# A change to a kernel

A Trainium2 kernel in raw Bass. Each change is traced through the code before it is run; then its result is given, and at the end why.

## The inputs

From the reference program:

~~~python
D_MODEL = 2048
BATCH = 1
SEQ = 256
DEPTH = 1
GRID_W = 64
CTX_LEN = 256
N_MOD = 6
RMS_EPS = 1e-6
RWKV_HEAD = 64
RWKV_DIM = D_MODEL
RWKV_HEADS = RWKV_DIM // RWKV_HEAD
N_DIR = 2
DECAY_LORA = 96
ICLR_LORA = 96
GATE_LORA = 256
LNX_EPS = 64e-5
GMLP_DIM = D_MODEL // 2
CHUNK = 128
GMLP_GROUPS = 8
GMLP_GROUP_CH = GMLP_DIM // GMLP_GROUPS
LN_EPS = 1e-5
D_FF = 5632
OFF_K = RWKV_DIM
OFF_V = 2 * RWKV_DIM
OFF_DEC = 3 * RWKV_DIM
OFF_ICLR = OFF_DEC + N_DIR * DECAY_LORA
OFF_GATE = OFF_ICLR + N_DIR * ICLR_LORA
RWKV_COLS = OFF_GATE + GATE_LORA
OFF_GATES = RWKV_COLS + 2 * GMLP_DIM
IN_COLS = OFF_GATES + 2 * D_MODEL
kernel_name = "hybrid_rwkv7_chunkmlp_convffn_dit_layer"
~~~

The reference program's inputs, by name, type and shape:

~~~text
x: float32 [1, 256, 2048]
c: float32 [1, 2048]
ctx: float32 [1, 256, 2048]
c_ctx: float32 [2048]
w_mod: float32 [1, 2048, 12288]
b_mod: float32 [1, 12288]
g_pre1: float32 [1, 2048]
g_post1: float32 [1, 2048]
g_pre2: float32 [1, 2048]
g_post2: float32 [1, 2048]
w_in: float32 [1, 2048, 12928]
conv_rwkv: float32 [1, 3, 6784]
w0: float32 [1, 2, 2048]
w_decay_up: float32 [1, 2, 96, 2048]
a0: float32 [1, 2, 2048]
w_iclr_up: float32 [1, 2, 96, 2048]
w_gate_up: float32 [1, 256, 2048]
k_k: float32 [1, 2048]
k_a: float32 [1, 2048]
r_k: float32 [1, 32, 64]
lnx_g: float32 [1, 2048]
lnx_b: float32 [1, 2048]
ln_v_g: float32 [1, 1024]
ln_v_b: float32 [1, 1024]
w_spatial: float32 [1, 8, 128, 128]
b_spatial: float32 [1, 8, 128]
w_proj_a: float32 [1, 2048, 2048]
w_proj_b: float32 [1, 1024, 2048]
w_out: float32 [1, 2048, 2048]
w_up: float32 [1, 2048, 11264]
conv_ffn: float32 [1, 3, 3, 11264]
w_down: float32 [1, 5632, 2048]
~~~

## The kernel

This version passes the check below. Parts that the changes do not touch are left out, as marked.

~~~python
from contextlib import ExitStack
import numpy as np
# ... lines 3 to 8 stand in the diff
D = 2048
KT = D // P
T = 256
TT = 512
HEAD = 64
C = 64
NCH = TT // C
PAIRS = D // P
LORA = 96
G = 1024
GG = G // P
FF = 5632
FT = FF // P
GRID = 64
ROWS = T // GRID
NMOD = 6 * KT
REG = KT * P
LEVELS = 6
# ... lines 27 to 36 left out
PK, PR, PV, PW0, PA0, PKK, PKA, PRK, PLG, PLB, PHW0, PHA0, PHKA, POKA = 0, 3, 6, 9, 11, 13, 14, 15, 16, 17, 18, 20, 22, 23
NPAR = 18
NPARX = 24
# ... lines 40 to 45 stand in the diff
        if name == phase:
            return total
        total = [a + b for a, b in zip(total, n)]
    raise ValueError(phase)
def layer_kernel(nc, io):
    ctx = ExitStack()
    with ctx:
        def sb(name, *shape):
            return ctx.enter_context(nc.sbuf_tensor(name, list(shape), F32))
        def bank(name):
# ... lines 56 to 64 stand in the diff
        score_mask = sb("score_mask", P, 2, P)
        off_mask = sb("off_mask", P, 2, LEVELS, C)
        eye2 = sb("eye2", P, C)
        scan_mask = sb("scan_mask", P, TT)
        modT = sb("modT", P, NMOD, 2)
# ... lines 70 to 84 left out
        rstd = sb("rstd", P, TT)
        gcol = sb("gcol", P, KT, 2)
        used = [0]
        def view(*shape):
            n = int(np.prod(shape))
            v = arena[:, used[0]:used[0] + n]
            used[0] += n
            assert used[0] <= ARENA, used
            if len(shape) == 1:
                return v
            names = "abcd"[:len(shape)]
            return v.rearrange("p (" + " ".join(names) + ") -> p " + " ".join(names),
                               **{k: s for k, s in zip(names, shape)})
# ... lines 98 to 123 left out
        yd = [view(T) for _ in range(2)]
        mod_sb = arena[:, used[0] - 2 * T:used[0]].rearrange("p (a b) -> p a b", b=P)
        rhs_sb = [view(C) for _ in range(2)]
        ST = [[view(HEAD) for _ in range(2)] for _ in range(2)]
# ... lines 128 to 136 stand in the diff
        bn = view(2, 2, 6)
        mv = view(2, 2)
        vrs = view(2)
# ... lines 140 to 162 stand in the diff
        loaded = [sem(f"region{r}_loaded") for r in range(4)]
        used = [sem(f"region{r}_used") for r in range(4)]
        consts_ld = sem("consts_loaded")
        x_ld = sem("x_loaded")
        seen = sem("waits_seen")
        act_step = sem("scalar_steps")
        dve_step = sem("vector_steps")
# ... lines 170 to 181 left out
        h_rdy = sem("h_latents_ready")
# ... lines 183 to 209 left out
        yr_ld = sem("rwkv_out_reloaded")
# ... lines 211 to 229 left out
        dev_rdy = sem("deviation_ready")
        dev2_rdy = sem("deviation_squares_ready")
# ... lines 232 to 237 stand in the diff
        vc_rdy = sem("gmlp_v_normed")
        gs_ps = sem("gmlp_spatial_done")
        gu_act = sem("gmlp_u_gelu_done")
        yg_rdy = sem("gmlp_out_ready")
        me_act = sem("merge_gates_ready")
        m_rdy = sem("merged_ready")
        o_sb = sem("w_out_copied")
        xr_ld = sem("x_reloaded")
        up_mid = sem("up_centre_tap_done")
        up_cv = sem("up_conv_done")
        up_act = sem("silu_done")
        ff_rdy = sem("ff_ready")
        dn_sb = sem("down_copied")
# ... lines 251 to 253 left out
        out_rdy = sem("output_ready")
        stored = sem("output_stored")
        def product_count(r, phase, k, i, per):
            return i * per + (loads_before(phase)[r] + k + 2)
        K_, R_, W0, A0, SSQ, W1, A1, V_ = range(8)
        SLOT = (K_, R_, V_)
        def item_count(i, n):
# ... lines 261 to 266 stand in the diff
            return v.rearrange("p (c t) -> p c t", t=C)
        class Steps:
            def __init__(self, eng, s):
                self.eng, self.sem, self.base, self.n, self.seen = eng, s, 0, 0, 0
                self.fixed = 0
            def tick(self, ins):
                ins.then_inc(self.sem, 1)
                self.n += 1
                return self.n
            def need(self, n):
                if n > self.seen:
                    self.eng.wait_ge(self.sem, self.base + n)
                    self.seen = n
            def enter(self, i, per):
                self.fixed += self.n
                self.base = i * per + self.fixed
                self.n = self.seen = 0
                self.per = per
            def straight(self):
                self.fixed += self.n
                self.base = self.fixed
                self.n = self.seen = 0
            def leave(self, passes):
                assert self.n == self.per, (self.n, self.per)
                self.fixed += self.per * passes
                self.base = self.fixed
                self.n = self.seen = 0
        def lora_tile(n):
            return lora_act[0:LORA, n] if n < 4 else gate_act[:, n - 4]
        four = [PB[0], PB[1], CH[0], CH[1]]
# ... lines 297 to 304 left out
        def _(sp):
# ... lines 306 to 331 left out
            def body(i, more):
                for k in range(4):
                    load(3, "pair", k, i, 4,
                         io["w_mod"][bass.ds(i * 4 + 32 + k, 1)].rearrange("a p n -> (a p) n"))
                    if k == 0 and more == 2:
                        load_head(0, i + 2)
                    if k == 0 and more >= 1:
                        sp.wait_ge(gb_ps, i + 1)
                        load_lora(i + 1)
                    if k == 0 and more == 2:
                        load_head(1, i + 2)
                if more == 2:
                    load_head(2, i + 2)
# ... lines 345 to 351 left out
            sp.wait_ge(pair_done, PAIRS + 1)
            sp.dma_start(vrow[:], io["lnv"].partition_broadcast(P)).then_inc(late_ld, 16)
            sp.dma_start(bsp[:], io["b_spatial"].partition_broadcast(P)).then_inc(late_ld, 16)
            sp.dma_start(wsp[:], io["w_spatial"]).then_inc(late_ld, 16)
            sp.dma_start(conv_all, io["conv_ffn"]).then_inc(cw_ld, 16)
            sp.wait_ge(yr_stored, 16 * PAIRS)
            sp.dma_start(yr, io["yr"]).then_inc(yr_ld, 16)
# ... lines 359 to 369 left out
            sp.wait_ge(m_rdy, KT + 1)
            sp.dma_start(xT[:], io["xT_all"][:, :, 0:T]).then_inc(xr_ld, 16)
            with sp.Fori(0, FT // 2) as i:
                for r in range(4):
                    load(r, "up", 0, i, 1, io["w_up"][bass.ds(i * 4 + r, 1)].rearrange("a p n -> (a p) n"))
            with sp.Fori(0, KT) as i:
                for r in range(4):
# ... lines 377 to 383 stand in the diff
            mm = nc.tensor.matmul
            def region(r, phase, k, i, per):
                pe.wait_ge(loaded[r], i * (16 * per) + 16 * (loads_before(phase)[r] + k + 1))
            def tile(r, kt, m=P):
                return ring[:, r, kt * m:(kt + 1) * m]
            def small():
                pe.sem_inc(seen, 1)
            for r in range(4):
                pe.sem_inc(used[r], 1)
            pe.sem_inc(proj_ps, 1)
            pe.sem_inc(pair_done, 1)
            pe.sem_inc(rs_rdy, 1)
            pe.sem_inc(kr_cp, 2)
            pe.sem_inc(yr_free, 1)
            def mod_tile(r, psum, n):
# ... lines 399 to 402 left out
                last.then_inc(used[r], 1)
# ... lines 404 to 415 left out
            pe.sem_inc(mod_cp, 1)
            pe.sem_inc(mod_rdy, 1)
            pe.sem_inc(mod_sum, 1)
# ... lines 419 to 473 left out
            def body(i, more):
# ... lines 475 to 487 left out
                for d in range(2):
# ... lines 489 to 508 left out
                    for ch in range(NCH):
                        for h in range(2):
                            rows, orow = slice(64 * h, 64 * h + 64), slice(64 - 64 * h, 128 - 64 * h)
# ... lines 512 to 555 left out
                for s in range(NCH):
                    if more >= 1 and 1 <= s <= 6:
                        project(i + 1, 2, s + 9, s + 10)
                    for d in range(2):
# ... lines 560 to 565 left out
                        for h in range(2):
                            rows, orow = slice(64 * h, 64 * h + 64), slice(64 - 64 * h, 128 - 64 * h)
# ... lines 568 to 612 left out
                mm(Q[0][:, 0:T], blk[:, :], ra, start=True, stop=True).then_inc(mean_ps, 1)
# ... lines 614 to 616 left out
                mm(Q[1][:, 0:T], blk[:, :], rb, start=True, stop=True).then_inc(var_ps, 1)
# ... lines 618 to 629 left out
            for h in range(2):
                for r in range(4):
                    region(r, "gv", h, 0, 0)
                    for k in range(4):
                        kt = 4 * r + k
                        for n in range(2):
# ... lines 636 to 650 stand in the diff
                        last = mm(CH[r % 2][:, n * P:(n + 1) * P], vcur[r % 2][:, n],
# ... lines 652 to 670 stand in the diff
            def add_square(src, first=False, last=False):
                m = mm(Q[0][:, 0:T], ones[:, :], src, start=first, stop=last)
                if last:
# ... lines 674 to 683 stand in the diff
                        add_square(sq[:, bass.ds(i * 4 + r - 1, 1), :].rearrange("p a b -> p (a b)"),
                                   first=first and r == 1)
            out_four(0, True)
            with pe.Fori(1, 4) as i:
                out_four(i, False)
            pe.wait_ge(o_sb, KT + 4)
            add_square(sq[:, KT - 1, :], last=True)
            for kt in range(KT):
                pe.wait_ge(sqt_rdy, kt + 1)
                add_square(sq[:, kt, :], first=kt == 0, last=kt == KT - 1)
            pe.sem_inc(up_cv, 2)
# ... lines 695 to 720 stand in the diff
                        add_square(sqd[1 - q], first=first)
            down_two(0, True)
            with pe.Fori(1, KT // 2) as i:
                down_two(i, False)
            pe.wait_ge(dn_sb, KT + 2)
            add_square(sqd[1], last=True)
        @block.scalar
        def _(act):
            A = Steps(act, act_step)
            f = nc.scalar.activation
            def product(r, phase, k, i, per):
                act.wait_ge(used[r], product_count(r, phase, k, i, per))
# ... lines 733 to 740 left out
            f(x_sq, hT[:], ACT.Square).then_inc(sq_rdy, 1)
            def mod_copy(i):
                product(3, "mod", 0, i, 1)
                act.wait_ge(mod_sum, i + 1)
                f(mod_sb, Q[0][:, :].rearrange("p (a b) -> p a b", b=P), ACT.Copy).then_inc(mod_cp, 1)
# ... lines 746 to 751 left out
            for kt in range(KT):
                f(hT[:, kt, T:TT], hT[:, kt, T:TT], ACT.Identity, scale=gcol[:, kt, 1:2],
                  bias=modT[:, kt, 1:2]).then_inc(hc_rdy, 1)
            for n in range(6):
                m = LORA if n < 4 else P
                product(n % 4, "lora", n // 4, 0, 0)
                f(lora_tile(n), PB[n % 2][0:m, :], ACT.Identity, scale=conv_lora[0:m, n, 1:2]).then_inc(lo_mid, 1)
# ... lines 759 to 797 left out
            def body(i, more):
                act.wait_ge(pair_done, i + 1)
                if more >= 1:
                    fetch(par_a, i + 1)
                act.wait_ge(vt_ps, i + 1)
                for h in range(2):
                    hr = slice(64 * h, 64 * h + 64)
                    last = f(VU[0][hr, :, h], chunks(CH[0][hr, :]), ACT.Copy)
                last.then_inc(vt_sb, 1)
                act.wait_ge(gb_ps, i + 1)
                act.wait_ge(bonv_rdy, i + 1)
                f(gT, CH[1][:, T:2 * T], ACT.Copy).then_inc(g_rdy, 1)
                for d in range(2):
                    for s in range(2):
                        act.wait_ge(xt_ps, i * 4 + 2 * d + s + 1)
                        f(XT[d][:, 4 * s:4 * s + 4], Q[2 * s + 1][:, :].rearrange("p (c n) -> p c n", c=4),
                          ACT.Copy).then_inc(xt_sb, 1)
                if more >= 1:
                    act.wait_ge(x_rdy, i * 2 + 2)
                    centre(i + 1, 1, par_a)
                    inputs(i + 1)
                product(3, "pair", 3, i, 4)
                f(mod_sb, CH[1][:, :].rearrange("p (a b) -> p a b", b=P), ACT.Copy).then_inc(mod_cp, 1)
                for s in range(NCH):
                    act.wait_ge(rhs_ps[1], i * NCH + s + 1)
                    f(rhs_sb[1], CH[1][:, 0:C], ACT.Copy).then_inc(rhs_cp[1], 1)
                    for d in range(2):
                        act.wait_ge(u_ps[d], i * NCH + s + 1)
                        f(VU[d][0:64, chunk_at(d, s), 1], CH[d][0:64, C:2 * C], ACT.Copy, scale=-1.0).then_inc(u_sb[d][1], 1)
                    if s >= 4:
                        for d in range(2):
                            ch = chunk_at(d, s)
                            act.wait_ge(y_ps[d], i * 4 + s - 3)
                            f(yd[d][:, ch * C:(ch + 1) * C], Q[2 * d][:, 0:C], ACT.Copy).then_inc(y_sb[d], 1)
                    if more >= 1 and s == NCH - 2:
                        centre(i + 1, 2, par_a)
                if more == 2:
                    act.wait_ge(x_rdy, i * 2 + 4)
                    fetch(par_ak, i + 2)
                    centre(i + 2, 0, par_ak)
                act.wait_ge(dev_rdy, i + 1)
                f(rb, ra, ACT.Square).then_inc(dev2_rdy, 1)
                act.wait_ge(var_ps, i + 1)
                A.need(A.tick(f(rb, Q[1][:, 0:T], ACT.Ln, scale=1.0 / HEAD, bias=scal[:, 2:3])))
                f(rb, rb, ACT.Exp, scale=-0.5).then_inc(rs_rdy, 1)
            with act.Fori(0, PAIRS - 2) as i:
                A.enter(i, 6)
                body(i, 2)
            A.leave(PAIRS - 2)
# ... lines 847 to 903 stand in the diff
            V = Steps(dve, dve_step)
            tt, ts, stt = nc.vector.tensor_tensor, nc.vector.tensor_scalar, nc.vector.scalar_tensor_tensor
            def product(r, phase, k, i, per):
                dve.wait_ge(used[r], product_count(r, phase, k, i, per))
            def flow(*ins):
                for x in ins:
                    V.need(V.tick(x))
# ... lines 911 to 914 left out
            ts(paramx[:, :, POKA:POKA + 1], params[:, :, PKA:PKA + 1], -0.5, 1.0, ALU.mult, ALU.add).then_inc(par_rdy, 1)
# ... lines 916 to 920 left out
            tt(csilp[:, :, 0:2], csil[:], cvec[:], ALU.mult).then_inc(csil_rdy, 1)
# ... lines 922 to 924 left out
            def mod_add(i):
                dve.wait_ge(mod_sum, i + 2)
                mod_out(Q[2][:, 0:8], i * 4).then_inc(mod_rdy, 1)
# ... lines 928 to 935 left out
            stt(gcol[:], modT[:, KT:2 * KT, :], 1.0, deep(gains[:, 0, :], 2), ALU.add, ALU.mult).then_inc(gcol_rdy, 1)
            dve.wait_ge(gcol_rdy, 1)
            for kt in range(KT):
                ts(hT[:, kt, 0:T], hT[:, kt, 0:T], gcol[:, kt, 0:1], modT[:, kt, 0:1], ALU.mult, ALU.add).then_inc(h_rdy, 1)
# ... lines 940 to 1008 left out
            def body(i, more):
# ... lines 1010 to 1084 left out
                tt(ra, yd[0], yd[1], ALU.add).then_inc(ysum_rdy, 1)
# ... lines 1086 to 1089 left out
                stt(ra, Q[0][:, 0:T], -1.0 / HEAD, ra, ALU.mult, ALU.add).then_inc(dev_rdy, 1)
# ... lines 1091 to 1097 left out
                tt(yr_out, ra, gT, ALU.mult).then_inc(pair_done, 1)
# ... lines 1099 to 1109 left out
            with dve.Fori(0, PAIRS - 2) as i:
                V.enter(i, BODY_STEPS)
                body(i, 2)
            V.leave(PAIRS - 2)
# ... lines 1114 to 1119 stand in the diff
                    m = V.tick(nc.vector.bn_stats(bn[:, n, h, :], vg[:, n, h * 512:(h + 1) * 512]))
            V.need(m)
            for n in range(2):
                nc.vector.bn_aggr(mv[:, n, :], bn[:, n].rearrange("p a b -> p (a b)")).then_inc(gv_st, 1)
            dve.wait_ge(gv_rs, 1)
# ... lines 1125 to 1156 stand in the diff
                m = [0] * KT
                for kt in range(KT + 1):
                    if kt < KT:
                        m[kt] = V.tick(stt(mixT[:, kt, :], mixT[:, kt, :], gcol[:, kt, 0:1], rstd[:, 0:T], ALU.mult, ALU.mult))
                    if kt:
                        V.need(m[kt - 1])
                        tt(out[:, kt - 1, :], xT[:, kt - 1, :], mixT[:, kt - 1, :], ALU.add).then_inc(done, 1)
            dve.wait_ge(xr_ld, 16)
# ... lines 1165 to 1206 stand in the diff
                pool.wait_ge(pair_done, i + 1)
                pool.wait_ge(x_rdy, i * 2 + 2)
                pool.sem_inc(seen, 1)
# ... lines 1210 to 1213 left out
                pool.sem_inc(seen, 1)
                nc.gpsimd.tensor_copy(VU[1][0:64, :, 0], VU[0][0:64, :, 0]).then_inc(vt_low, 1)
                nc.gpsimd.tensor_copy(VU[1][64:128, :, 1], VU[0][64:128, :, 1]).then_inc(vt_all, 1)
                pool.wait_ge(pair_done, i + 2)
                pool.sem_inc(seen, 1)
# ... lines 1219 to 1224 stand in the diff
def columns(v):
    v = v.reshape(v.shape[:-1] + (-1, P))
# ... lines 1227 to 1241 left out
def host_layout(a):
# ... lines 1243 to 1258 left out
    up = np.zeros((PAIRS, P, 6, P), w.dtype)
# ... lines 1260 to 1264 left out
    cv = a["conv_rwkv"][0]
# ... lines 1266 to 1293 left out
def kernel(**inputs):
# ... lines 1295 to 1298 left out
    io = {k: nc.dram_tensor(k + "_dram", v.shape, F32, kind="ExternalInput").ap() for k, v in arrays.items()}
    io["outT"] = nc.dram_tensor("out_dram", (P, KT, T), F32, kind="ExternalOutput").ap()
    io["yr"] = nc.dram_tensor("yr_scratch", (P, KT, T), F32).ap()
# ... lines 1302 to 1305 left out
~~~

## The check

Each version is built for the chip and then run in the instruction-level simulator with its race detector on. The run must end, and the outputs must be finite and agree with the reference within bounds. A version can fail by a data race, a semaphore race, a deadlock, NaN or inf, wrong values, a read of memory that it has not written, or a refusal by the build. The simulator fills memory that was never written with NaN and refuses most reads of bytes that still belong to an earlier tile. The race detector takes semaphore waits and drains, with what follows from them, as order. Queue order serves between TensorE's matmuls and transposes, except in the row-tile case below; on another engine it does not order a compute instruction's write after an earlier compute instruction's read, whatever the distance. It also counts as data races, when nothing orders them, two engines on one PSUM bank and 32-partition quadrant, reads included; two matmuls from different row tiles of one tiling mode into one bank and quadrant; and two Pool instructions in which different Q7 cores both read or both write the same 16 partitions, the cores being counted from each operand's start partition. A wait on an engine's compute instruction covers its earlier compute instructions. Most reads of SBUF or PSUM bytes last written under another tensor's name are refused, padding included.

## Change 1, to the kernel above

~~~diff
--- before.py
+++ after.py
@@ -3,6 +3,7 @@
 import concourse.bass as bass
 from concourse import mybir
 F32 = mybir.dt.float32
+F32R = mybir.dt.float32r
 ALU = mybir.AluOpType
 ACT = mybir.ActivationFunctionType
 P = 128
@@ -40,6 +41,11 @@
 PHASES = [("mod", (8, 8, 8, 8)), ("lora", (2, 2, 1, 1)), ("pair", (PAIRS, PAIRS, PAIRS, 4 * PAIRS)),
           ("gv", (2, 2, 2, 2)), ("gu", (2, 2, 2, 2)), ("merge", (KT,) * 4), ("out", (4,) * 4),
           ("up", (FT // 2,) * 4), ("down", (KT,) * 4)]
+SPLIT = {"gu": 0, "merge": GG, "out": GG + 4 * KT, "up": GG + 5 * KT, "down": GG + 5 * KT + 2 * FT}
+def width(phase, r):
+    if phase == "down":
+        return FT // 4 * P
+    return G if (phase, r) == ("merge", 3) else REG
 def loads_before(phase):
     total = [0, 0, 0, 0]
     for name, n in PHASES:
@@ -56,9 +62,14 @@
             return ctx.enter_context(nc.psum_tensor(name, [P, 512], F32))
         def sem(name):
             return ctx.enter_context(nc.semaphore(name))
+        at_ring = (nc.sbuf_base + 31) // 32 * 32
         ring = sb("ring", P, 4, REG)
+        at_hT = nc.sbuf_base
         hT = sb("hT", P, KT, TT)
+        at_arena = nc.sbuf_base
         arena = sb("arena", P, ARENA)
+        def rounded(name, base, offset, *shape):
+            return nc.alloc_sbuf_tensor_at(name, [P, *shape], F32R, offset=base + 4 * offset)
         ident = sb("ident", P, P)
         ones = sb("ones", P, P)
         blk = sb("blk", P, P)
@@ -128,9 +139,14 @@
         STw = [view(HEAD) for _ in range(2)]
         ra, rb, rc, yr_out = view(T), view(T), view(T), view(T)
         x_sq = arena[:, 8192:8192 + KT * TT].rearrange("p (a b) -> p a b", a=KT)
-        used[0] = 0
-        yg = view(GG, T)
-        vg = view(2, G)
+        def at(offset, *shape):
+            used[0] = offset
+            return view(*shape)
+        xT = at(0, KT, T)
+        yg_hi, yg_lo = at(0, GG, T), view(GG, T)
+        w_hi = at(KT * T, 2, REG)
+        FFA = KT * T + 2 * REG
+        vg = at(FFA, 2, G)
         vrow = view(2, G)
         bsp = view(GG, P)
         wsp = view(GG, P)
@@ -140,23 +156,39 @@
         ug = [view(T) for _ in range(2)]
         vcur = [view(2, P) for _ in range(2)]
         ssp = [view(T) for _ in range(2)]
+        assert used[0] <= FFA + 2 * KT * T
+        m_hi, m_lo = at(FFA, KT, T), view(KT, T)
+        sq = view(KT, T)
+        h_hi = at(FFA + 2 * KT * T, KT, T)
+        h_lo = hT[:, :, T:TT]
+        yr, yr_hi = view(KT, T), view(KT, T)
         sga, sgb = view(T), view(T)
         mta, mtb = view(T), view(T)
-        assert used[0] <= 12288
-        yr = arena[:, 12288:12288 + KT * T].rearrange("p (a b) -> p a b", a=KT)
-        used[0] = 0
-        xT = view(KT, T)
-        mixT = view(KT, T)
-        sq = view(KT, T)
-        used[0] = 2 * KT * T
-        ffT = view(FT, T)
+        assert used[0] <= FFA + 2 * FT * T
+        ff_hi, ff_lo = at(FFA, FT, T), view(FT, T)
+        conv_all = view(FT // 2, 4, 9)
         convw_a, convw_v = view(4, 9), view(4, 9)
-        cv = [view(T) for _ in range(4)]
-        sil = [view(T) for _ in range(2)]
         sqd = [view(T) for _ in range(2)]
-        mT = arena[:, 22000:22000 + KT * T].rearrange("p (a b) -> p a b", a=KT)
-        conv_all = arena[:, 26200:26200 + FT // 2 * 36].rearrange("p (a b c) -> p a b c", b=4, c=9)
-        h2T = hT[:, :, T:TT]
+        off_flat = off_mask[:].rearrange("p a b c -> p (a b c)")
+        cv = [off_flat[:, n * T:(n + 1) * T] for n in range(3)] + [scan_mask[:, 0:T]]
+        sil = [scan_mask[:, T:2 * T], score_mask[:].rearrange("p a b -> p (a b)")]
+        mixT = hT[:, :, 0:T]
+        x_out = w_hi.rearrange("p a b -> p (a b)").rearrange("p (a b) -> p a b", a=KT)
+        h2_lo, h2_hi = hT[:, :, 0:T], hT[:, :, T:TT]
+        w_hi_r = rounded("w_hi_r", at_arena, KT * T, 2, REG)
+        w_lo_r = rounded("w_lo_r", at_ring, 0, 4, REG)
+        yg_hi_r = rounded("yg_hi_r", at_arena, 0, GG, T)
+        yg_lo_r = rounded("yg_lo_r", at_arena, GG * T, GG, T)
+        m_hi_r = rounded("m_hi_r", at_arena, FFA, KT, T)
+        m_lo_r = rounded("m_lo_r", at_arena, FFA + KT * T, KT, T)
+        h_hi_r = rounded("h_hi_r", at_arena, FFA + 2 * KT * T, KT, T)
+        yr_lo_r = rounded("yr_lo_r", at_arena, FFA + 3 * KT * T, KT, T)
+        yr_hi_r = rounded("yr_hi_r", at_arena, FFA + 4 * KT * T, KT, T)
+        ff_hi_r = rounded("ff_hi_r", at_arena, FFA, FT, T)
+        ff_lo_r = rounded("ff_lo_r", at_arena, FFA + FT * T, FT, T)
+        hT_r = rounded("hT_r", at_hT, 0, KT, TT)
+        h_lo_r = hT_r[:, :, T:TT]
+        h2_lo_r, h2_hi_r = hT_r[:, :, 0:T], hT_r[:, :, T:TT]
         PB = [bank("PB0"), bank("PB1")]
         CH = [bank("CH0"), bank("CH1")]
         Q = [bank(f"Q{n}") for n in range(4)]
@@ -232,6 +264,16 @@
         var_ps = sem("variance_done")
         rs_rdy = sem("readout_rstd_ready")
         late_ld = sem("late_constants_loaded")
+        hi_rdy = sem("weight_high_ready")
+        lo_rdy = sem("weight_low_ready")
+        hh_rdy = sem("h_high_ready")
+        hl_rdy = sem("h_low_ready")
+        yrh_rdy = sem("rwkv_high_ready")
+        yrl_rdy = sem("rwkv_low_ready")
+        pool_hi = sem("activation_high_ready")
+        pool_lo = sem("activation_low_ready")
+        h2_raw = sem("h2_ready")
+        h2h_rdy = sem("h2_high_ready")
         gv_act = sem("gmlp_v_gelu_done")
         gv_st = sem("gmlp_v_stats")
         gv_rs = sem("gmlp_v_rstd")
@@ -261,6 +303,8 @@
             return i * 4 + (n // 2 + 2)
         def proj_count(i, n):
             return i * 5 + n
+        def split_count(phase, i, r):
+            return i * 4 + (SPLIT[phase] + r + 1)
         def seg(v):
             return v.rearrange("p (s t) -> p s t", s=2)
         def chunks(v):
@@ -377,7 +421,7 @@
                     load(r, "down", 0, i, 1, io["w_down"][bass.ds(i * 4 + r, 1)].rearrange("a p n -> (a p) n"))
             for g in range(4):
                 sp.wait_ge(out_rdy, 4 * g + 4)
-                sp.dma_start(io["outT"][:, 4 * g:4 * g + 4, :], mixT[:, 4 * g:4 * g + 4, :]).then_inc(stored, 16)
+                sp.dma_start(io["outT"][:, 4 * g:4 * g + 4, :], x_out[:, 4 * g:4 * g + 4, :]).then_inc(stored, 16)
             sp.wait_ge(stored, 64)
         @block.tensor
         def _(pe):
@@ -636,15 +680,24 @@
                             last = mm(Q[2 * h + n][:, :], hT[:, kt, n * P:(n + 1) * P],
                                       ring[:, r, k * 512:(k + 1) * 512], start=(kt == 0), stop=(kt == KT - 1))
                     last.then_inc(used[r], 1)
+            def split_tile(phase, i, r):
+                pe.wait_ge(lo_rdy, split_count(phase, i, r))
+            def exact(out, r, k, hi, lo, start, stop):
+                cols = slice(k * P, (k + 1) * P)
+                mm(out, w_hi_r[:, r % 2, cols], hi, start=start, stop=False)
+                mm(out, w_hi_r[:, r % 2, cols], lo, start=False, stop=False)
+                return mm(out, w_lo_r[:, r, cols], hi, start=False, stop=stop)
             pe.wait_ge(late_ld, 48)
+            pe.wait_ge(hh_rdy, 1)
+            pe.wait_ge(hl_rdy, 1)
             pe.sem_inc(yg_rdy, 2)
             pe.sem_inc(gs_ps, 2)
             with pe.Fori(0, 2) as i:
                 for r in range(4):
-                    region(r, "gu", 0, i, 1)
+                    split_tile("gu", i, r)
                     pe.wait_ge(yg_rdy, i * 4 + r + 1)
                     for kt in range(KT):
-                        last = mm(PB[r % 2][:, 0:T], tile(r, kt), hT[:, kt, 0:T], start=(kt == 0), stop=(kt == KT - 1))
+                        last = exact(PB[r % 2][:, 0:T], r, kt, h_hi_r[:, kt], h_lo_r[:, kt], kt == 0, kt == KT - 1)
                     last.then_inc(used[r], 1)
                     pe.wait_ge(vc_rdy, i * 4 + r + 1)
                     for n in range(2):
@@ -652,19 +705,20 @@
                                   wsp[:, bass.ds(i * 4 + r, 1), :].rearrange("p a b -> p (a b)"), start=True, stop=True)
                     last.then_inc(gs_ps, 1)
             pe.wait_ge(yg_rdy, GG + 2)
-            pe.wait_ge(yr_ld, 16)
+            pe.wait_ge(yrl_rdy, 1)
+            pe.wait_ge(pool_lo, GG)
             pe.sem_inc(me_act, 2)
             pe.sem_inc(m_rdy, 1)
             with pe.Fori(0, KT) as i:
                 for r in range(4):
-                    region(r, "merge", 0, i, 1)
+                    split_tile("merge", i, r)
                     if r < 2:
                         pe.wait_ge(me_act, i * 2 + r + 1)
                     else:
                         pe.wait_ge(m_rdy, i + 1)
-                    src, n = ((hT, KT), (hT, KT), (yr, KT), (yg, GG))[r]
+                    hi, lo, n = ((h_hi_r, h_lo_r, KT), (h_hi_r, h_lo_r, KT), (yr_hi_r, yr_lo_r, KT), (yg_hi_r, yg_lo_r, GG))[r]
                     for kt in range(n):
-                        last = mm(Q[r][:, 0:T], tile(r, kt), src[:, kt, 0:T], start=(kt == 0), stop=(kt == n - 1))
+                        last = exact(Q[r][:, 0:T], r, kt, hi[:, kt], lo[:, kt], kt == 0, kt == n - 1)
                     last.then_inc(used[r], 1)
             pe.wait_ge(m_rdy, KT + 1)
             pe.sem_inc(o_sb, 4)
@@ -674,10 +728,12 @@
                     m.then_inc(ssq_ps, 1)
             def out_four(i, first):
                 for r in range(4):
-                    region(r, "out", 0, i, 1)
+                    split_tile("out", i, r)
                     pe.wait_ge(o_sb, i * 4 + r + 1)
                     for kt in range(KT):
-                        last = mm(four[r][:, 0:T], tile(r, kt), mT[:, kt, :], start=(kt == 0), stop=(kt == KT - 1))
+                        if first and r == 0:
+                            pe.wait_ge(pool_lo, GG + kt + 1)
+                        last = exact(four[r][:, 0:T], r, kt, m_hi_r[:, kt], m_lo_r[:, kt], kt == 0, kt == KT - 1)
                     last.then_inc(used[r], 1)
                     if r or not first:
                         pe.wait_ge(o_sb, i * 4 + r + 4)
@@ -695,26 +751,26 @@
             pe.sem_inc(ff_rdy, 2)
             def up_four(i, first):
                 for r in range(4):
-                    region(r, "up", 0, i, 1)
+                    split_tile("up", i, r)
                     pe.wait_ge(up_cv, i * 2 + 1 + r // 2)
                     for kt in range(KT):
                         if first and r == 0:
                             pe.wait_ge(h_rdy, KT + kt + 1)
-                        last = mm(four[r][:, 0:T], tile(r, kt), h2T[:, kt, :], start=(kt == 0), stop=(kt == KT - 1))
+                        last = exact(four[r][:, 0:T], r, kt, h2_hi_r[:, kt], h2_lo_r[:, kt], kt == 0, kt == KT - 1)
                     last.then_inc(used[r], 1)
             up_four(0, True)
             with pe.Fori(1, FT // 2) as i:
                 up_four(i, False)
-            pe.wait_ge(ff_rdy, FT + 2)
+            pe.wait_ge(pool_lo, GG + KT + FT)
             pe.sem_inc(dn_sb, 2)
             def down_two(i, first):
                 for q in range(2):
                     pe.wait_ge(dn_sb, i * 2 + q + 1)
                     for r in range(4):
-                        region(r, "down", q, i, 2)
+                        split_tile("down", i * 2 + q, r)
                         for k in range(FT // 4):
                             kt = r * (FT // 4) + k
-                            last = mm(Q[2 + q][:, 0:T], tile(r, k), ffT[:, kt, :], start=(kt == 0), stop=(kt == FT - 1))
+                            last = exact(Q[2 + q][:, 0:T], r, k, ff_hi_r[:, kt], ff_lo_r[:, kt], kt == 0, kt == FT - 1)
                         last.then_inc(used[r], 1)
                     if q or not first:
                         pe.wait_ge(dn_sb, i * 2 + q + 2)
@@ -847,57 +903,117 @@
             body(PAIRS - 2, 1)
             body(PAIRS - 1, 0)
             act.wait_ge(pair_done, PAIRS + 1)
+            f(h_hi_r[:, :, :], hT[:, :, 0:T], ACT.Copy).then_inc(hh_rdy, 1)
+            def high(phase, i, r):
+                i, r = (i, r) if r < 4 else (i + 1, r - 4)
+                act.wait_ge(loaded[r], i * 16 + 16 * (loads_before(phase)[r] + 1))
+                if r < 2:
+                    act.wait_ge(used[r + 2], i + (loads_before(phase)[r + 2] + 1))
+                else:
+                    act.wait_ge(used[r - 2], i + (loads_before(phase)[r - 2] + 2))
+                n = width(phase, r)
+                f(w_hi_r[:, r % 2, 0:n], ring[:, r, 0:n], ACT.Copy).then_inc(hi_rdy, 1)
+            def highs(phase, i, r, n, then):
+                if i == n - 1 and r >= 2 if isinstance(i, int) else False:
+                    if then:
+                        high(then, 0, r - 2)
+                else:
+                    high(phase, i, r + 2)
+            def fours(n, body, first=0):
+                for i in range(first):
+                    body(i)
+                with act.Fori(first, n - 1) as i:
+                    body(i)
+                body(n - 1)
             for h in range(2):
                 product(3, "gv", h, 0, 0)
                 for n in range(2):
                     f(vg[:, n, h * 512:(h + 1) * 512], Q[2 * h + n][:, :], ACT.Gelu).then_inc(gv_act, 1)
+            high("gu", 0, 0)
+            high("gu", 0, 1)
             act.wait_ge(gv_st, 2)
             A.need(A.tick(f(vrs, mv[:, :, 1], ACT.Ln, bias=scal[:, 1:2])))
             f(vrs, vrs, ACT.Exp, scale=-0.5).then_inc(gv_rs, 1)
             act.preload_act_table(ACT.Gelu)
-            with act.Fori(0, 2) as i:
-                for r in range(4):
+            def gu_four(i):
+                for r in range(4):
+                    highs("gu", i, r, 2, "merge")
                     act.wait_ge(yg_rdy, i * 4 + r + 1)
                     product(r, "gu", 0, i, 1)
                     f(ug[r % 2], PB[r % 2][:, 0:T], ACT.Gelu).then_inc(gu_act, 1)
+                    if isinstance(i, int) and (i, r) == (0, 0):
+                        act.wait_ge(yr_ld, 16)
+                        f(yr_hi_r[:, :, :], yr, ACT.Copy).then_inc(yrh_rdy, 1)
+            gu_four(0)
+            gu_four(1)
             act.preload_act_table(ACT.Sigmoid)
-            with act.Fori(0, KT) as i:
+            def merge_four(i):
                 act.wait_ge(m_rdy, i + 1)
-                for r, o in ((0, sga), (1, sgb)):
-                    product(r, "merge", 0, i, 1)
-                    f(o, Q[r][:, 0:T], ACT.Sigmoid).then_inc(me_act, 1)
-            act.wait_ge(m_rdy, KT + 1)
-            with act.Fori(0, 4) as i:
-                for r in range(4):
+                for r in range(4):
+                    highs("merge", i, r, KT, "out")
+                    if r < 2:
+                        product(r, "merge", 0, i, 1)
+                        f((sga, sgb)[r], Q[r][:, 0:T], ACT.Sigmoid).then_inc(me_act, 1)
+            fours(KT, merge_four)
+            def out_four(i):
+                for r in range(4):
+                    highs("out", i, r, 4, "up")
                     product(r, "out", 0, i, 1)
-                    at = bass.ds(i * 4 + r, 1)
-                    f(mixT[:, at, :].rearrange("p a b -> p (a b)"), four[r][:, 0:T], ACT.Copy)
-                    f(sq[:, at, :].rearrange("p a b -> p (a b)"), four[r][:, 0:T], ACT.Square).then_inc(o_sb, 1)
+                    to = bass.ds(i * 4 + r, 1)
+                    f(mixT[:, to, :].rearrange("p a b -> p (a b)"), four[r][:, 0:T], ACT.Copy)
+                    f(sq[:, to, :].rearrange("p a b -> p (a b)"), four[r][:, 0:T], ACT.Square).then_inc(o_sb, 1)
+            fours(4, out_four)
             rms(2, rstd[:, 0:T], Q[0][:, 0:T], T)
             for kt in range(KT):
                 act.wait_ge(x1_rdy, kt + 1)
                 f(sq[:, kt, :], xT[:, kt, :], ACT.Square).then_inc(sqt_rdy, 1)
             rms(3, rstd[:, 0:T], Q[0][:, 0:T], T)
+            for kt in range(KT):
+                act.wait_ge(h2_raw, kt + 1)
+                f(h2_hi_r[:, kt], h2_lo[:, kt], ACT.Copy).then_inc(h2h_rdy, 1)
             act.preload_act_table(ACT.Silu)
             act.wait_ge(cw_ld, 16)
             A.straight()
-            with act.Fori(0, FT // 2) as i:
-                A.enter(i, 1)
+            def silu(i, j):
+                act.wait_ge(up_cv, i * 2 + j + 3)
+                f(sil[j], cv[2 * j], ACT.Silu).then_inc(up_act, 1)
+            def up_four(i, first=False):
+                if not first:
+                    act.wait_ge(up_mid, i * 4)
                 A.need(A.tick(f(convw_a, conv_all[:, bass.ds(i, 1)].rearrange("p a m n -> p (a m) n"), ACT.Copy)))
                 for r in range(4):
+                    highs("up", i, r, FT // 2, "down")
                     product(r, "up", 0, i, 1)
                     if r % 2 == 0:
                         act.wait_ge(ff_rdy, i * 2 + r // 2 + 1)
                     f(cv[r], four[r][:, 0:T], ACT.Identity, scale=convw_a[:, r, 4:5]).then_inc(up_mid, 1)
-                for j in range(2):
-                    act.wait_ge(up_cv, i * 2 + j + 3)
-                    f(sil[j], cv[2 * j], ACT.Silu).then_inc(up_act, 1)
-            A.leave(FT // 2)
-            with act.Fori(0, KT // 2) as i:
-                for q in range(2):
-                    product(3, "down", q, i, 2)
-                    f(mixT[:, bass.ds(i * 2 + q, 1), :].rearrange("p a b -> p (a b)"), Q[2 + q][:, 0:T], ACT.Copy)
-                    f(sqd[q], Q[2 + q][:, 0:T], ACT.Square).then_inc(dn_sb, 1)
+                    if r == 1 and not first:
+                        silu(i - 1, 1)
+                    if r == 3:
+                        silu(i, 0)
+            up_four(0, True)
+            A.straight()
+            with act.Fori(1, FT // 2 - 1) as i:
+                A.enter(i - 1, 1)
+                up_four(i)
+            A.leave(FT // 2 - 2)
+            up_four(FT // 2 - 1)
+            silu(FT // 2 - 1, 1)
+            def down_one(i, q, last=False):
+                for r in range(4):
+                    if r < 2 or not last:
+                        k, to = (q, r + 2) if r < 2 else (q + 1, r - 2)
+                        act.wait_ge(loaded[to], i * 32 + 16 * (loads_before("down")[to] + k + 1))
+                        act.wait_ge(used[r], i * 2 + (loads_before("down")[r] + q + 2))
+                        f(w_hi_r[:, r % 2, 0:FT // 4 * P], ring[:, to, 0:FT // 4 * P], ACT.Copy).then_inc(hi_rdy, 1)
+                product(3, "down", q, i, 2)
+                f(mixT[:, bass.ds(i * 2 + q, 1), :].rearrange("p a b -> p (a b)"), Q[2 + q][:, 0:T], ACT.Copy)
+                f(sqd[q], Q[2 + q][:, 0:T], ACT.Square).then_inc(dn_sb, 1)
+            with act.Fori(0, KT // 2 - 1) as i:
+                down_one(i, 0)
+                down_one(i, 1)
+            down_one(KT // 2 - 1, 0)
+            down_one(KT // 2 - 1, 1, True)
             rms(4, rstd[:, 0:T], Q[0][:, 0:T], T)
         @block.vector
         def _(dve):
@@ -1114,6 +1230,20 @@
             body(PAIRS - 2, 1)
             body(PAIRS - 1, 0)
             dve.wait_ge(pair_done, PAIRS + 1)
+            dve.wait_ge(hh_rdy, 1)
+            tt(h_lo_r, hT[:, :, 0:T], h_hi, ALU.subtract).then_inc(hl_rdy, 1)
+            def low(phase, i, r):
+                dve.wait_ge(hi_rdy, split_count(phase, i, r))
+                r, n = r % 4, width(phase, r % 4)
+                tt(w_lo_r[:, r, 0:n], ring[:, r, 0:n], w_hi[:, r % 2, 0:n], ALU.subtract).then_inc(lo_rdy, 1)
+            def lows(phase, i, r, n, then):
+                if isinstance(i, int) and i == n - 1 and r >= 2:
+                    if then:
+                        low(then, 0, r - 2)
+                else:
+                    low(phase, i, r + 2)
+            low("gu", 0, 0)
+            low("gu", 0, 1)
             dve.wait_ge(gv_act, 4)
             for n in range(2):
                 for h in range(2):
@@ -1125,32 +1255,44 @@
             for n in range(2):
                 flow(ts(vg[:, n], vg[:, n], mv[:, n, 0:1], vrs[:, n:n + 1], ALU.subtract, ALU.mult))
             dve.wait_ge(late_ld, 48)
-            with dve.Fori(0, 2) as i:
-                V.enter(i, 8)
-                for r in range(4):
-                    at = (i * 4 + r) * P
+            for i in range(2):
+                for r in range(4):
+                    to = slice((i * 4 + r) * P, (i * 4 + r + 1) * P)
                     dve.wait_ge(gs_ps, i * 4 + r + 1)
-                    flow(tt(vcur[r % 2], vg[:, :, bass.ds(at, P)],
-                            vrow[:, 0, bass.ds(at, P)][:, None, :].to_broadcast([P, 2, P]), ALU.mult))
-                    tt(vcur[r % 2], vcur[r % 2], vrow[:, 1, bass.ds(at, P)][:, None, :].to_broadcast([P, 2, P]),
+                    flow(tt(vcur[r % 2], vg[:, :, to], vrow[:, 0, to][:, None, :].to_broadcast([P, 2, P]), ALU.mult))
+                    tt(vcur[r % 2], vcur[r % 2], vrow[:, 1, to][:, None, :].to_broadcast([P, 2, P]),
                        ALU.add).then_inc(vc_rdy, 1)
+                    lows("gu", i, r, 2, "merge")
                     dve.wait_ge(gs_ps, i * 4 + r + 3)
                     flow(tt(ssp[r % 2].rearrange("p (a b) -> p a b", a=2),
                             CH[r % 2][:, 0:T].rearrange("p (a b) -> p a b", a=2),
-                            bsp[:, bass.ds(i * 4 + r, 1), :].to_broadcast([P, 2, P]), ALU.add))
+                            bsp[:, i * 4 + r:i * 4 + r + 1, :].to_broadcast([P, 2, P]), ALU.add))
                     dve.wait_ge(gu_act, i * 4 + r + 1)
-                    tt(yg[:, bass.ds(i * 4 + r, 1), :].rearrange("p a b -> p (a b)"), ssp[r % 2], ug[r % 2],
-                       ALU.mult).then_inc(yg_rdy, 1)
-            V.leave(2)
-            with dve.Fori(0, KT) as i:
+                    tt(yg_lo[:, i * 4 + r, :], ssp[r % 2], ug[r % 2], ALU.mult).then_inc(yg_rdy, 1)
+                    if (i, r) == (0, 1):
+                        dve.wait_ge(yrh_rdy, 1)
+                        tt(yr_lo_r[:, :, :], yr, yr_hi, ALU.subtract).then_inc(yrl_rdy, 1)
+            def merge_four(i):
+                for r in range(4):
+                    lows("merge", i, r, KT, "out")
+                    if r >= 2:
+                        o, g = ((mta, sga), (mtb, sgb))[r - 2]
+                        product(r, "merge", 0, i, 1)
+                        dve.wait_ge(me_act, i * 2 + r + 1)
+                        m = V.tick(tt(o, g, Q[r][:, 0:T], ALU.mult))
+                V.need(m)
+                tt(m_lo[:, bass.ds(i, 1), :].rearrange("p a b -> p (a b)"), mta, mtb, ALU.add).then_inc(m_rdy, 1)
+            V.straight()
+            with dve.Fori(0, KT - 1) as i:
                 V.enter(i, 2)
-                for r, o, g in ((2, mta, sga), (3, mtb, sgb)):
-                    product(r, "merge", 0, i, 1)
-                    dve.wait_ge(me_act, i * 2 + r + 1)
-                    m = V.tick(tt(o, g, Q[r][:, 0:T], ALU.mult))
-                V.need(m)
-                tt(mT[:, bass.ds(i, 1), :].rearrange("p a b -> p (a b)"), mta, mtb, ALU.add).then_inc(m_rdy, 1)
-            V.leave(KT)
+                merge_four(i)
+            V.leave(KT - 1)
+            merge_four(KT - 1)
+            with dve.Fori(0, 3) as i:
+                for r in range(4):
+                    low("out", i, r + 2)
+            for r in range(4):
+                lows("out", 3, r, 4, "up")
             def normed_residual(n, gain, at, out, done):
                 flow(tt(gcol[:, :, 0], modT[:, at:at + KT, 0], gains[:, gain, :], ALU.mult))
                 dve.wait_ge(rstd_rdy, n)
@@ -1165,42 +1307,81 @@
             stt(gcol[:, :, 1], modT[:, 4 * KT:5 * KT, 0], 1.0, gains[:, 2, :], ALU.add, ALU.mult)
             normed_residual(2, 1, 2 * KT, xT, x1_rdy)
             dve.wait_ge(rstd_rdy, 3)
-            for kt in range(KT + 1):
+            for kt in range(KT + 2):
                 if kt < KT:
-                    m1 = V.tick(stt(h2T[:, kt, :], xT[:, kt, :], gcol[:, kt, 1:2], rstd[:, 0:T], ALU.mult, ALU.mult))
-                if kt:
+                    m1 = V.tick(stt(h2_lo[:, kt, :], xT[:, kt, :], gcol[:, kt, 1:2], rstd[:, 0:T], ALU.mult, ALU.mult))
+                if 1 <= kt <= KT:
                     V.need(m0)
-                    ts(h2T[:, kt - 1, :], h2T[:, kt - 1, :], modT[:, 3 * KT + kt - 1, 0:1], None, ALU.add).then_inc(h_rdy, 1)
+                    ts(h2_lo[:, kt - 1, :], h2_lo[:, kt - 1, :], modT[:, 3 * KT + kt - 1, 0:1], None, ALU.add).then_inc(h2_raw, 1)
+                if kt >= 2:
+                    dve.wait_ge(h2h_rdy, kt - 1)
+                    tt(h2_lo_r[:, kt - 2], h2_lo[:, kt - 2], h2_hi[:, kt - 2], ALU.subtract).then_inc(h_rdy, 1)
                 m0 = m1
             def grid(v):
                 return v.rearrange("p (r c) -> p r c", r=ROWS)
             side = [(a, b) for a in (-1, 0, 1) for b in (-1, 0, 1) if (a, b) != (0, 0)]
+            def taps(i, j, half, prev):
+                if half == 0:
+                    dve.wait_ge(up_mid, i * 4 + 2 * j + 2)
+                for n in range(4 * half, 4 * half + 4):
+                    a, b = side[n]
+                    for q in range(2):
+                        r = 2 * j + q
+                        orow, irow = slice(max(0, -a), ROWS - max(0, a)), slice(max(0, a), ROWS - max(0, -a))
+                        ocol, icol = slice(max(0, -b), GRID - max(0, b)), slice(max(0, b), GRID - max(0, -b))
+                        if n:
+                            V.need(prev[q])
+                        w = 3 * (a + 1) + b + 1
+                        last = stt(grid(cv[r])[:, orow, ocol], grid(four[r][:, 0:T])[:, irow, icol],
+                                   convw_v[:, r, w:w + 1], grid(cv[r])[:, orow, ocol], ALU.mult, ALU.add)
+                        if (n, q) != (7, 1):
+                            prev[q] = V.tick(last)
+                if half:
+                    last.then_inc(up_cv, 1)
+                return prev
+            def gated(i, j):
+                dve.wait_ge(up_act, i * 2 + j + 1)
+                tt(ff_lo[:, bass.ds(i * 2 + j, 1), :].rearrange("p a b -> p (a b)"), sil[j], cv[2 * j + 1],
+                   ALU.mult).then_inc(ff_rdy, 1)
+            def up_four(i, carry):
+                lows("up", i, 0, FT // 2, "down")
+                if carry is not None:
+                    dve.wait_ge(dve_step, V.base)
+                    taps(i - 1, 1, 1, carry)
+                lows("up", i, 1, FT // 2, "down")
+                if carry is not None:
+                    dve.wait_ge(up_cv, i * 2 + 2)
+                V.need(V.tick(nc.vector.tensor_copy(convw_v, conv_all[:, bass.ds(i, 1)].rearrange("p a m n -> p (a m) n"))))
+                prev = taps(i, 0, 0, [0, 0])
+                if carry is not None:
+                    gated(i - 1, 1)
+                lows("up", i, 2, FT // 2, "down")
+                taps(i, 0, 1, prev)
+                lows("up", i, 3, FT // 2, "down")
+                prev = taps(i, 1, 0, [0, 0])
+                gated(i, 0)
+                return prev
             dve.wait_ge(cw_ld, 16)
-            with dve.Fori(0, FT // 2) as i:
-                V.enter(i, 31)
-                V.need(V.tick(nc.vector.tensor_copy(convw_v, conv_all[:, bass.ds(i, 1)].rearrange("p a m n -> p (a m) n"))))
-                for j in range(2):
-                    dve.wait_ge(up_mid, i * 4 + 2 * j + 2)
-                    prev = [0, 0]
-                    for n, (a, b) in enumerate(side):
-                        for q in range(2):
-                            r = 2 * j + q
-                            orow, irow = slice(max(0, -a), ROWS - max(0, a)), slice(max(0, a), ROWS - max(0, -a))
-                            ocol, icol = slice(max(0, -b), GRID - max(0, b)), slice(max(0, b), GRID - max(0, -b))
-                            if n:
-                                V.need(prev[q])
-                            w = 3 * (a + 1) + b + 1
-                            last = stt(grid(cv[r])[:, orow, ocol], grid(four[r][:, 0:T])[:, irow, icol],
-                                       convw_v[:, r, w:w + 1], grid(cv[r])[:, orow, ocol], ALU.mult, ALU.add)
-                            if (n, q) != (7, 1):
-                                prev[q] = V.tick(last)
-                    last.then_inc(up_cv, 1)
-                for j in range(2):
-                    dve.wait_ge(up_act, i * 2 + j + 1)
-                    tt(ffT[:, bass.ds(i * 2 + j, 1), :].rearrange("p a b -> p (a b)"), sil[j], cv[2 * j + 1],
-                       ALU.mult).then_inc(ff_rdy, 1)
-            V.leave(FT // 2)
-            normed_residual(4, 3, 5 * KT, mixT, out_rdy)
+            V.straight()
+            up_four(0, None)
+            V.straight()
+            with dve.Fori(1, FT // 2 - 1) as i:
+                V.enter(i - 1, 31)
+                up_four(i, [0, 0])
+            V.leave(FT // 2 - 2)
+            prev = up_four(FT // 2 - 1, [0, 0])
+            taps(FT // 2 - 1, 1, 1, prev)
+            gated(FT // 2 - 1, 1)
+            def low_down(i, k):
+                dve.wait_ge(hi_rdy, i * 8 + (SPLIT["down"] + k + 3))
+                r, n = (k + 2) % 4, FT // 4 * P
+                tt(w_lo_r[:, r, 0:n], ring[:, r, 0:n], w_hi[:, r % 2, 0:n], ALU.subtract).then_inc(lo_rdy, 1)
+            with dve.Fori(0, KT // 2 - 1) as i:
+                for k in range(8):
+                    low_down(i, k)
+            for k in range(6):
+                low_down(KT // 2 - 1, k)
+            normed_residual(4, 3, 5 * KT, x_out, out_rdy)
         @block.gpsimd
         def _(pool):
             with pool.Fori(0, PAIRS) as i:
@@ -1219,6 +1400,22 @@
                 pool.dma_start(io["yr"][:, bass.ds(i, 1), :].rearrange("p a b -> p (a b)"), yr_out).then_inc(yr_stored, 16)
                 pool.wait_ge(yr_stored, i * 16 + 16)
                 pool.sem_inc(yr_free, 1)
+            def split(ready, count, hi, lo, hi_r, lo_r, i, n):
+                hi, lo, hi_r, lo_r = (one(v, i) for v in (hi, lo, hi_r, lo_r))
+                pool.wait_ge(ready, count)
+                pool.sem_inc(seen, 1)
+                nc.gpsimd.tensor_copy(hi_r, lo).then_inc(pool_hi, 1)
+                pool.wait_ge(pool_hi, n)
+                pool.sem_inc(seen, 1)
+                nc.gpsimd.tensor_tensor(lo_r, lo, hi, ALU.subtract).then_inc(pool_lo, 1)
+            def one(v, i):
+                return v[:, bass.ds(i, 1), :].rearrange("p a b -> p (a b)")
+            with pool.Fori(0, GG) as i:
+                split(yg_rdy, i + 3, yg_hi, yg_lo, yg_hi_r, yg_lo_r, i, i + 1)
+            with pool.Fori(0, KT) as i:
+                split(m_rdy, i + 2, m_hi, m_lo, m_hi_r, m_lo_r, i, i + (GG + 1))
+            with pool.Fori(0, FT) as i:
+                split(ff_rdy, i + 3, ff_hi, ff_lo, ff_hi_r, ff_lo_r, i, i + (GG + KT + 1))
 def tiles(w):
     k, n = w.shape
     return w.reshape(k // P, P, n // P, P).transpose(2, 1, 0, 3).reshape(n // P, P, -1)
~~~

### Trace

1. The hunks in order.
- `F32R`, `SPLIT`, `width`, `split_count`: dtype, tile numbering, widths.
- `at_ring`, `at_hT`, `at_arena`, `rounded`: second tensor names placed over `ring`, `hT` and `arena`.
- New arena layout with `FFA = KT * T + 2 * REG` = 8192. `cv` and `sil` move into the mask tensors, `mixT` into `hT[:, :, 0:T]`, `x_out` onto `w_hi`.
- Ten new semaphores. The output DMA reads `x_out`.
- PE: `exact` issues three fp32r matmuls per k into the same banks as before, waiting on `lo_rdy` and `pool_lo`.
- ACT: `high` copies `ring` into `w_hi_r`; loops are peeled; `silu` is shifted.
- DVE: `low` writes `w_lo_r`; `h_lo_r`, `yr_lo_r`, `h2_lo_r` are written; taps are pipelined.
- Pool: `split` over yg, m and ff.

2. Names of the new tensors. `rounded` calls `nc.alloc_sbuf_tensor_at(name, ..., F32R, offset=base + 4 * offset)`. So `h_hi_r` is a tensor with its own name over arena elements 16384 to 20480. `h_hi = at(FFA + 2 * KT * T, KT, T)` is a view of `arena` over the same elements (8192 + 8192 = 16384).

3. Who writes those bytes before the first read through `h_hi`? ACT does, after `act.wait_ge(pair_done, PAIRS + 1)`: `f(h_hi_r[:, :, :], hT[:, :, 0:T], ACT.Copy).then_inc(hh_rdy, 1)`. DVE then runs `dve.wait_ge(hh_rdy, 1)` and `tt(h_lo_r, hT[:, :, 0:T], h_hi, ALU.subtract)`. The order is sound. The bytes, however, were last written under the name `h_hi_r` and are read under the name `arena`. The check refuses most reads of bytes last written under another tensor's name. The wait forces the write to come first, so this read meets the refusal on every schedule. It is the first new DVE instruction after the pair phase.

4. Does the pattern recur? It does, four more times.
- `low` reads `w_hi[:, r % 2, 0:n]` (an `arena` view) after `high` wrote `w_hi_r`.
- `tt(yr_lo_r, yr, yr_hi, ...)` reads `yr_hi` (arena 24576 to 28672) after ACT wrote `yr_hi_r`.
- Pool's `tensor_tensor(lo_r, lo, hi, ...)` reads `hi` after `tensor_copy(hi_r, lo)`.
- `tt(h2_lo_r[...], h2_lo, h2_hi, ...)` reads `h2_hi` under `hT` after ACT wrote it under `hT_r`.

No printed line rewrites these bytes under the reading name in between. The PE reads match their writers' names: `w_hi_r`, `w_lo_r`, `h_hi_r`, and `hT_r` for `h_lo_r`.

5. Build questions, which would come earlier. The largest arena layout is `ff_lo` ending at 8192 + 2·11264 = 30720, plus `conv_all` 792, `convw` 72 and `sqd` 512, giving 32096 elements. The old layout of the same phase ended at 26200 + 792 = 26992. The definition of `ARENA` is left out, so `assert used[0] <= ARENA` cannot be evaluated here. The printed asserts can be. From 8192: `vg` 2048, `vrow` 2048, `bsp` 1024, `wsp` 1024, 30 for the statistics, and 3·512 for `ug`, `vcur`, `ssp` give 15902 ≤ 16384. The merge layout ends at 28672 + 1024 = 29696 ≤ 30720. Both hold. On fp32r as an output of ACT, DVE or Pool, the Trainium skill does not say.

6. `hi_rdy` and `lo_rdy` counts. `SPLIT` gives gu 0, merge 8, out 72, up 88, down 176. Tile (gu, 0, 0) is ACT's first `high`, so `hi_rdy` = 1 and `split_count` = 1. `highs("gu", 1, 2, 2, "merge")` issues `high("merge", 0, 0)`, the ninth increment, and `split_count("merge", 0, 0)` = 9. In DVE's loop `low("out", i, r + 2)` with i = 1, r = 3 waits for 4 + 72 + 6 = 82, which is tile (out, 2, 1) = 8 + 72 + 2 = 82. `low_down(0, 0)` waits for 179, tile (down, 0, 2) = 176 + 3. The last is i = 7, k = 5: 56 + 184 = 240 = 176 + 64. The counts agree end to end.

7. Reuse of the `w_hi` slot. `loads_before("gu")` is (28, 28, 27, 75). `used[r]` starts at 1. `high("gu", 0, 2)` waits for `used[0]` ≥ 28 + 2 = 30, which is the product of tile (gu, 0, 0), the last reader of slot 0. `high("gu", 1, 0)` waits for `used[2]` ≥ 1 + 27 + 1 = 29, the product of (gu, 0, 2). DVE's read of the slot precedes `lo_rdy`, which precedes that product, so one wait covers both readers. The ring reload waits inside `load`, whose lines are left out; the product follows `lo_rdy`, so the in-place `w_lo_r` write is behind it.

8. Deadlock in the gu phase? DVE issues `low("gu", 0, 0)` and `low("gu", 0, 1)` before `dve.wait_ge(gv_act, 4)`. ACT issues both `high` calls after the Gelu copies and before `act.wait_ge(gv_st, 2)`, so no cycle forms. In the loop `vc_rdy` is incremented before `lows` waits for `hi_rdy` = 3. That needs `used[0]` = 30, which PE gives before `pe.wait_ge(vc_rdy, ...)`. The chain advances.

9. `h_lo_r` overwrites `hT[:, :, T:TT]`. The printed gv matmuls read `hT[:, kt, n * P:(n + 1) * P]` with n < 2, columns 0 to 256 only. The pair-phase readers sit behind `dve.wait_ge(pair_done, PAIRS + 1)`, and their own lines are left out.

10. `m_lo` (12288 to 16384) lies over `bsp`, `wsp`, `ug`, `vcur`, `ssp`. Its first write follows `product(r, "merge", 0, i, 1)`, and PE starts merge after `pe.wait_ge(yg_rdy, GG + 2)`, so the gu readers are done. Pool writes `m_hi_r` over `vg` and `vrow` after `m_rdy` ≥ 2, later still. `xT` reloads over yg after `sp.wait_ge(m_rdy, KT + 1)`, which follows the last merge product.

11. ACT's writes to `mixT` lose `act.wait_ge(m_rdy, KT + 1)`. They now follow `product(r, "out", ...)`, and PE waits `pe.wait_ge(m_rdy, KT + 1)` before the out phase, so the same order arrives through PE. `sq` (16384) over `h_hi_r` is closed by the same chain.

12. The up phase. ACT rewrites `convw_a` after `act.wait_ge(up_mid, i * 4)`, which covers its four earlier readers. DVE rewrites `convw_v` after `dve.wait_ge(up_cv, i * 2 + 2)`: at i = 1 that is 4 = 2 + two increments, the last taps of trip 0. Ticks per trip are 7 + 1 + 8 + 7 + 8 = 31, matching `V.enter(i - 1, 31)`. `cv[2]` at i = 1 waits for `ff_rdy` ≥ 4, given by `gated(0, 1)`, which needs `silu(0, 1)`, issued at r = 1 before it. No cycle appears here.

13. Weighing. The counts, slot reuse and moved buffers traced above close on quoted waits. The unseen `ARENA` and the legality of fp32r outputs leave some room for a build refusal, but no printed line shows one. The fault of step 3 is certain on every schedule: `h_hi` is read under `arena` right after a write under `h_hi_r`, ahead of the repeats in step 4. The run is expected to stop there with a refused read of bytes that belong to another tensor.

Verdict before the run: it reads memory that it has not written, or goes out of bounds (chance of passing: 12 in 100).

### Result

The version read memory that it had not written, or went out of bounds.

~~~text
RuntimeError: Attempt to read data for sbuf tensor arena (id: 8) accessed memory that's potentially conflicting with
  - h_hi_r_55 (line 72, 
~~~

## Trying a fix

Step 3 of the trace found this fault. The message's arena (id: 8) is the tensor behind the view h_hi, and h_hi_r_55 is the name under which ACT wrote those bytes; the text is cut after line 72. Step 4 lists the four kinds of repeat, all mended here through the writer's name.

~~~diff
--- before.py
+++ after.py
@@ -1232,9 +1232,9 @@
             dve.wait_ge(pair_done, PAIRS + 1)
             dve.wait_ge(hh_rdy, 1)
-            tt(h_lo_r, hT[:, :, 0:T], h_hi, ALU.subtract).then_inc(hl_rdy, 1)
+            tt(h_lo_r, hT[:, :, 0:T], h_hi_r[:, :, :], ALU.subtract).then_inc(hl_rdy, 1)
             def low(phase, i, r):
                 dve.wait_ge(hi_rdy, split_count(phase, i, r))
                 r, n = r % 4, width(phase, r % 4)
-                tt(w_lo_r[:, r, 0:n], ring[:, r, 0:n], w_hi[:, r % 2, 0:n], ALU.subtract).then_inc(lo_rdy, 1)
+                tt(w_lo_r[:, r, 0:n], ring[:, r, 0:n], w_hi_r[:, r % 2, 0:n], ALU.subtract).then_inc(lo_rdy, 1)
             def lows(phase, i, r, n, then):
                 if isinstance(i, int) and i == n - 1 and r >= 2:
@@ -1272,5 +1272,5 @@
                     if (i, r) == (0, 1):
                         dve.wait_ge(yrh_rdy, 1)
-                        tt(yr_lo_r[:, :, :], yr, yr_hi, ALU.subtract).then_inc(yrl_rdy, 1)
+                        tt(yr_lo_r[:, :, :], yr, yr_hi_r[:, :, :], ALU.subtract).then_inc(yrl_rdy, 1)
             def merge_four(i):
                 for r in range(4):
@@ -1316,5 +1316,5 @@
                 if kt >= 2:
                     dve.wait_ge(h2h_rdy, kt - 1)
-                    tt(h2_lo_r[:, kt - 2], h2_lo[:, kt - 2], h2_hi[:, kt - 2], ALU.subtract).then_inc(h_rdy, 1)
+                    tt(h2_lo_r[:, kt - 2], h2_lo[:, kt - 2], h2_hi_r[:, kt - 2], ALU.subtract).then_inc(h_rdy, 1)
                 m0 = m1
             def grid(v):
@@ -1376,5 +1376,5 @@
                 dve.wait_ge(hi_rdy, i * 8 + (SPLIT["down"] + k + 3))
                 r, n = (k + 2) % 4, FT // 4 * P
-                tt(w_lo_r[:, r, 0:n], ring[:, r, 0:n], w_hi[:, r % 2, 0:n], ALU.subtract).then_inc(lo_rdy, 1)
+                tt(w_lo_r[:, r, 0:n], ring[:, r, 0:n], w_hi_r[:, r % 2, 0:n], ALU.subtract).then_inc(lo_rdy, 1)
             with dve.Fori(0, KT // 2 - 1) as i:
                 for k in range(8):
@@ -1408,5 +1408,5 @@
                 pool.wait_ge(pool_hi, n)
                 pool.sem_inc(seen, 1)
-                nc.gpsimd.tensor_tensor(lo_r, lo, hi, ALU.subtract).then_inc(pool_lo, 1)
+                nc.gpsimd.tensor_tensor(lo_r, lo, hi_r, ALU.subtract).then_inc(pool_lo, 1)
             def one(v, i):
                 return v[:, bass.ds(i, 1), :].rearrange("p a b -> p (a b)")
~~~

Every high part is now read under the name that wrote it, at the same addresses and behind the same waits, so no count or space total moves. The subtractions now mix an F32 and an F32R input, which a build rule might refuse. The first fault stopped the run early, so a race over the moved buffers, or with left-out pair-phase readers, may still be hidden. Passing is more likely than not. Chance of passing: 72 in 100.

The patched version passed the check.

The pass confirms that the six swapped reads were all the renaming the check needed, and that DVE and Pool accept an F32 with an F32R input; it was not run on a chip. No hunk was run alone. The patch only quiets the check: each subtraction reads the same bytes behind the same waits. It gives up no overlap. The race that the forecast left open did not show in the simulator.

## Why change 1 failed

The rule is the check's own: most reads of bytes last written under another tensor's name are refused, these among them, and no wait lifts that. Before the change every view of these bytes was cut from `ring`, `hT` or `arena` itself, so writer and reader shared a name; `rounded` gave the same bytes a second one.

By the code a chip would read the same bytes either way; only the checker objects (not run on a chip).

The trace in hindsight. The verdict was right, and step 3 decided it with the cause that the message names.

Step 4 is false in "four more times": the pattern recurs on five lines, since `low_down` also reads `w_hi[:, r % 2, 0:n]` after ACT writes `w_hi_r`. The patched version has none of the five.

The result settles both doubts of step 5: the version was built and ran, so the `ARENA` assert held and fp32r outputs were accepted. Steps 5, 7 and 9 rested in part on left-out lines (`ARENA`, the body of `load`, the pair-phase readers of `hT`). The patched version changes no wait, so its pass supports steps 6 to 12 for the simulator alone.

To carry over. When a change places a second named tensor over existing SBUF, whether for another dtype as here or for any other reason, list every read of those bytes and check that it uses the name of the last writer. A correct semaphore wait does not lift this refusal; reading through the writer's tensor does.
